# A change to a kernel

A Trainium2 kernel in Tile for eight cores. Each change is traced through the code before it is run; then its result is given, and at the end why.

## The inputs

From the reference program:

~~~python
D_MODEL = 2048
BATCH = 1
SEQ = 512
DEPTH = 2
HEAD_DIM = 128
GRID_W = 64
NA_HEADS = 6
NA_WIN_H = 8
NA_WIN_W = 16
DN_HEADS = 6
DN_CONV = 5
DN_CHUNK = 64
MEM_HEADS = 4
MEM_LEN = 256
DIFF_HEADS = 6
DIFF_VDIM = 2 * HEAD_DIM
Q_BLOCK = 128
ROPE_THETA = 10000.0
EPS = 1e-6
N_EVEN = (DEPTH + 1) // 2
N_ODD = DEPTH // 2
NA_W = NA_HEADS * HEAD_DIM
DN_W = DN_HEADS * HEAD_DIM
MEM_W = MEM_HEADS * HEAD_DIM
DIFF_W = DIFF_HEADS * DIFF_VDIM
MIX_W = NA_W + DN_W + MEM_W
EVEN_IN = 4 * NA_W + 4 * DN_W + 4 * DN_HEADS + 2 * MEM_W
ODD_IN = 4 * DIFF_W + 2 * MEM_W
kernel_name = 'hybrid_grid_encoder_block'
_drawn_inputs = setup_float32
def setup_float32(seed: int = 0) -> dict:
    key = jax.random.key(0)
    keys = iter(jax.random.split(key, 40))
    def nrm(shape, scale):
        return jax.random.normal(next(keys), shape, jnp.float32) * scale
    def gain(shape):
        return 1.0 + nrm(shape, 0.05)
    D = D_MODEL
    return {
        'x': nrm((BATCH, SEQ, D), 1.0),
        'mem': nrm((BATCH, MEM_LEN, D), 1.0),
        'mem_norm_g': gain((D,)),
        'e_ln_g': gain((N_EVEN, D)),
        'e_w_in': nrm((N_EVEN, D, EVEN_IN), D ** -0.5),
        'e_w_mem_kv': nrm((N_EVEN, D, 2 * MEM_W), D ** -0.5),
        'e_w_out': nrm((N_EVEN, MIX_W, D), MIX_W ** -0.5),
        'na_q_norm': gain((N_EVEN, HEAD_DIM)),
        'na_k_norm': gain((N_EVEN, HEAD_DIM)),
        'na_rpb': nrm((N_EVEN, NA_HEADS, 2 * NA_WIN_H - 1, 2 * NA_WIN_W - 1), 0.1),
        'dn_conv_w': nrm((N_EVEN, DN_CONV, 3 * DN_W), DN_CONV ** -0.5),
        'dn_a_log': jnp.log(jax.random.uniform(next(keys), (N_EVEN, 2, DN_HEADS), jnp.float32, 1.0, 16.0)),
        'dn_dt_bias': nrm((N_EVEN, 2, DN_HEADS), 0.1),
        'dn_out_norm': gain((N_EVEN, HEAD_DIM)),
        'e_mem_q_norm': gain((N_EVEN, HEAD_DIM)),
        'e_mem_k_norm': gain((N_EVEN, HEAD_DIM)),
        'o_ln_g': gain((N_ODD, D)),
        'o_w_in': nrm((N_ODD, D, ODD_IN), D ** -0.5),
        'o_w_mem_kv': nrm((N_ODD, D, 2 * MEM_W), D ** -0.5),
        'o_w_out': nrm((N_ODD, MIX_W, D), MIX_W ** -0.5),
        'df_q_norm': gain((N_ODD, HEAD_DIM)),
        'df_k_norm': gain((N_ODD, HEAD_DIM)),
        'df_lambda': nrm((N_ODD, 4, HEAD_DIM), 0.1),
        'df_subln': gain((N_ODD, DIFF_VDIM)),
        'o_mem_q_norm': gain((N_ODD, HEAD_DIM)),
        'o_mem_k_norm': gain((N_ODD, HEAD_DIM)),
    }
def setup_float32(seed=0):
    import zlib
    import numpy as np
    out = dict(_drawn_inputs(seed))
    spreads = {}
    factors = {'mem_norm_g': 8.0,
     'na_q_norm': 8.0,
     'na_k_norm': 8.0,
     'na_rpb': 8.0,
     'dn_dt_bias': 8.0,
     'dn_out_norm': 2.832,
     'e_mem_q_norm': 8.0,
     'e_mem_k_norm': 8.0,
     'df_q_norm': 3.924,
     'df_k_norm': 3.598,
     'df_subln': 12.436,
     'o_mem_q_norm': 8.0,
     'o_mem_k_norm': 8.0}
    for name, (base, spread) in spreads.items():
        noise = np.random.default_rng([zlib.crc32(name.encode()), seed]).standard_normal(out[name].shape)
        drawn = base * np.exp(spread * noise) if base else spread * noise
        out[name] = __import__('jax').numpy.asarray(drawn.astype(out[name].dtype))
    for name, factor in factors.items():
        out[name] = (out[name] * factor).astype(out[name].dtype)
    return out
def setup_inputs():
    return {k: jnp.asarray(v).astype(jnp.bfloat16) for k, v in setup_float32(0).items()}
~~~

## The kernel

This version passes the check below. Parts that the changes do not touch are left out, as marked.

~~~python
import math
import contextlib
import numpy as np
import ml_dtypes
import concourse.bass as bass
from concourse.replica_groups import get_cc_xor_peer_info
from concourse import mybir
BF = mybir.dt.bfloat16
F32 = mybir.dt.float32
HF = mybir.dt.float16
AF = mybir.ActivationFunctionType
OP = mybir.AluOpType
AX = mybir.AxisListType
EPS = 1e-6
NW = (0, 0, 66, 14)
D, T, HD = 2048, 512, 128
NEG = -1e30
SC = HD ** -0.5
LAM_INIT = 0.8 - 0.6 * math.exp(-0.3 * 1)
# ... lines 20 to 135 left out
class _Order:
# ... lines 137 to 141 left out
    def run(self, gens):
        q = [[g, []] for g in gens]
        while q:
            pick, best = None, None
            for e in q:
                if any(isinstance(n, str) and n not in self.ev for n in e[1]):
                    continue
                r = max([self.c.ready(n) for n in e[1] if not isinstance(n, str)] + [0.0])
                if r <= self.c.free["pe"] + 0.1:
                    pick = e
                    break
                if best is None or r < best[0]:
                    best = (r, e)
            if pick is None:
                pick = best[1]
            try:
                y = next(pick[0])
                pick[1] = list(y) if isinstance(y, (list, tuple)) else [y]
            except StopIteration:
                q.remove(pick)
def kernel(tc, ins, outs):
# ... lines 163 to 165 left out
    PE, V, A, G, SP = [_Eng(e, n, clk) for e, n in ((nc.tensor, "pe"), (nc.vector, "v"), (nc.scalar, "a"), (nc.gpsimd, "g"), (nc.sync, "sp"))]
# ... lines 167 to 171 left out
    d_uf = nc.inline_tensor(C["uf"], name="c_uf")
    d_sel = nc.inline_tensor(C["sel"], name="c_sel")
    d_coh = nc.inline_tensor(C["coh"], name="c_coh")
    pid = nc.partition_id()
# ... lines 176 to 178 left out
    w0 = kview(ins["e_w_in"][0])
# ... lines 180 to 184 left out
    with es:
        cp = es.enter_context(tc.sbuf_pool(name="cp", bufs=1))
# ... lines 187 to 190 left out
        def psf(tag="ps", shape=(128, 512), dt=F32):
            t_ = ps.tile(list(shape), dt, name="pst_" + tag, tag=tag, bufs=NB[tag])
            h = hist[tag]
            nm = t_[:].tensor.name
            if len(h) >= NB[tag]:
                h.sort(key=lambda k: clk.last.get(k, 1e9))
                clk.tm[nm] = clk.last.get(h.pop(0), 0.0) + 0.1
            h.append(nm)
            return t_
        def pst16(tag="ps"):
            return psf(tag, (128, 1024), HF)
        xr = cp.tile([128, 4, D], BF, name="xr")
        hx = cp.tile([128, 8, 2 * T + 8], HF, name="hx")
        W2 = cp.tile([128, 16, 4, 256], BF, name="W2")
        mixall = cp.tile([128, 8, 2, T], HF, name="mixall")
        hT2 = hx
        mine2 = cp.tile([128, 2 * T + 8], HF, name="mine2")
        mine = mine2[:, 0:2 * T].rearrange("p (a f) -> p a f", a=2)
        x1b = cp.tile([128, 2, T], HF, name="x1b")
        xown = cp.tile([128, 4, 256], BF, name="xown")
        oall = hx[:].bitcast(BF).rearrange("p r f -> p (r f)")[:, 0:8192].rearrange("p (t r f) -> p t r f", t=4, r=8)
        Wo = [xr[:, 2 * i:2 * i + 2, :].rearrange("p b d -> p (b d)").rearrange("p (k f) -> p k f", k=16) for i in range(2)]
        cbf = cp.tile([128, C["cbf"].shape[1]], BF, name="cbf")
        cmk = cp.tile([128, 512], BF, name="cmk")
        chf = cp.tile([128, C["chf"].shape[1]], HF, name="chf")
        cid = cp.tile([128, 128], BF, name="cid")
        idf = cp.tile([128, 128], F32, name="idf")
        uf = cp.tile([128, 4, 128], F32, name="uf")
        sel = cp.tile([128, 6], F32, name="sel")
        rowsE = cp.tile([16, 128], BF, name="rowsE")
        rowsA = cp.tile([37, 128], BF, name="rowsA")
        rowsB = cp.tile([11, 128], BF, name="rowsB")
        coh = cp.tile([62, 191], BF, name="coh")
        rp = cp.tile([16, 62], BF, name="rp")
        cols = cp.tile([128, 64], F32, name="cols")
# ... lines 226 to 230 left out
        identh = cp.tile([128, 128], HF, name="identh")
        ident = identh[:]
        hh = pid % 6
        xb = x.rearrange("(b p) d -> p b d", p=128)
        abv = cp.tile([128, 2, 12], BF, name="abv")
        V.memset(rp[:], 0.0)
        SP.dma_start(out=cid[:], in_=d_cid[:, :])
        for cb in range(4):
            SP.dma_start(out=xr[:, :, cb * 512:(cb + 1) * 512], in_=xb[:, :, cb * 512:(cb + 1) * 512])
        G.dma_start(out=sel[:], in_=d_sel[bass.ds(pid, 1), :, :].rearrange("c p n -> (c p) n"))
        G.dma_start(out=abv[:, 0, :], in_=ins["dn_a_log"][0].rearrange("a b -> (a b)").partition_broadcast(128))
        G.dma_start(out=abv[:, 1, :], in_=ins["dn_dt_bias"][0].rearrange("a b -> (a b)").partition_broadcast(128))
        A.dma_start(out=rowsE[:], in_=ins["e_ln_g"][0].rearrange("(k p) -> k p", p=128))
# ... lines 244 to 248 left out
        rpb = ins["na_rpb"][0][bass.ds(hh, 1), :, :].rearrange("h r e -> (h r) e")
        for j in (1, 0, 2):
            row(A, rowsA, 16, f"conv{j}", ins["dn_conv_w"][0][:, bass.ds(hh * 128 + j * 768, 128)], 5)
        row(A, rowsA, 16, "mem_g", ins["mem_norm_g"].rearrange("(k p) -> k p", p=128), 16)
        for nm in ["na_q_norm", "na_k_norm", "dn_out_norm", "e_mem_q_norm", "e_mem_k_norm", "o_mem_k_norm"]:
            row(G, rowsA, 16, nm, ins[nm][:, :], 1)
        G.dma_start(out=rp[0:15, 0:31], in_=rpb)
        G.dma_start(out=rp[1:16, 31:62], in_=rpb)
        G.dma_start(out=coh[:], in_=d_coh[:, :])
        for nm in ["df_q_norm", "df_k_norm", "o_mem_q_norm"]:
            row(G, rowsB, 53, nm, ins[nm][:, :], 1)
        row(G, rowsB, 53, "subln", ins["df_subln"][0].rearrange("(k p) -> k p", p=128), 2)
        row(G, rowsB, 53, "lam", ins["df_lambda"][0], 4)
        row(G, rowsB, 53, "o_ln", ins["o_ln_g"][0].rearrange("(c k p) -> c k p", p=128, k=2)[bass.ds(pid, 1), :, :].rearrange("c k p -> (c k) p"), 2)
        ones = cp.tile([128, 128], BF, name="ones")
        V.memset(ones[:], 1.0)
        epsT = cp.tile([128, 1], F32, name="epsT")
        V.memset(epsT[:], EPS)
        lnsc = cp.tile([128, 1], F32, name="lnsc")
# ... lines 268 to 270 left out
        G.tensor_copy(out=idf[:], in_=identb)
        tp = psf("ps", (128, 1024), BF)
        PE.transpose(tp[:, :16], rowsE[:, :], identb[:16, :16])
        V.tensor_copy(cols[:, 0:16], tp[:, :16])
        def col(name, k=0):
            return cols[:, R[name] + k:R[name] + k + 1]
# ... lines 277 to 283 stand in the diff
            if eng is A:
                A.activation(junk[:], src, AF.Square, accum_out=ss[:, hf, tb:tb + 1])
            else:
                V.scalar_tensor_tensor(out=junk[:], in0=src, scalar=1.0, in1=src, op0=OP.mult, op1=OP.mult, accum_out=ss[:, hf, tb:tb + 1])
        def xpose(xt, k, nb, tags=TAGS):
            p = psf(tags[k % len(tags)], (128, 1024), BF)
            for b in range(nb):
                PE.transpose(p[:, b * 128:(b + 1) * 128], xt[:, b, k * 128:(k + 1) * 128], identb)
            return p[:, :nb * 128]
        rcT = cp.tile([128, 4], F32, name="rcT")
# ... lines 294 to 300 stand in the diff
            V.tensor_copy(rcb[:, :nb, :], rc_[:].unsqueeze(2).to_broadcast([128, nb, 128]))
            return rc_, rcb
        def rowbc(rcb, nb, nm):
            pr = psf("iv")
            for tb in range(nb):
                PE.matmul(pr[:, tb * 128:(tb + 1) * 128], lhsT=rcb[:, tb, :], rhs=ident, start=(tb == 0), stop=(tb == nb - 1))
            Rb_ = cp.tile([128, nb * 128], F32, name="Rb" + nm) if nb == 2 else RbT
            A.copy(Rb_[:], pr[:, :nb * 128])
            return Rb_
        def xprep():
# ... lines 311 to 323 stand in the diff
            V.tensor_copy(cols[:, 16:53], tp[:, :37])
            for i, nm in enumerate(["na_q_norm", "e_mem_q_norm"]):
                V.tensor_scalar(out=gs[:, i:i + 1], in0=col(nm), scalar1=SC, scalar2=None, op0=OP.mult)
        def proj(wslice, hs, n=T, tag="pj", ko=range(16)):
            m = 16 * len(hs)
            yield [wslice(0)]
            p = psf(tag)
# ... lines 331 to 335 left out
        def rms_bc(srcs, n, count, bias_exp=None, dt=F32, sc=0.25, tg=("f32", 4)):
            sqs_ = []
            for s in srcs:
                sq = wk.tile([128, T], HF, name="sq", bufs=2) if tg[0] == "f32" else wk.tile([128, T], HF, name="sq", tag="sqd", bufs=1)
                A.activation(sq[:, :n], s, AF.Square, scale=sc)
                sqs_.append(sq)
            yield [sq[:] for sq in sqs_]
            p = psf()
# ... lines 344 to 346 left out
            A.activation(l[:, :n], p[:, :n], AF.Ln, scale=1.0 / (count * sc * sc), bias=epsT[:])
            r = l if dt == F32 else wk.tile([128, T], dt, name="rbcb", bufs=1)
            if bias_exp is None:
                A.activation(r[:, :n], l[:, :n], AF.Exp, scale=-0.5)
            else:
                A.activation(r[:, :n], l[:, :n], AF.Exp, scale=-0.5, bias=bias_exp)
            return r
        def silu_to(dst, src, gain=None, tg=("f32", 4)):
            e = wk.tile([128, T], F32, name="sge", tag=tg[0], bufs=tg[1])
            A.activation(e[:], src, AF.Exp, scale=-1.0)
            A.activation(e[:], e[:], AF.Ln, bias=1.0)
            A.activation(e[:], e[:], AF.Exp, scale=-1.0)
# ... lines 359 to 370 left out
        def softmax(sp, n, dst, mul=None):
            m = wk.tile([128, 1], F32, name="smm", bufs=4)
            V.tensor_reduce(out=m[:], in_=sp, axis=AX.X, op=OP.max, negate=True)
            e = wk.tile([128, T], HF, name="sme", bufs=3)
            s = wk.tile([128, 1], F32, name="sms", bufs=4)
            A.activation(e[:, :n], sp, AF.Exp, bias=m[:], accum_out=s[:])
# ... lines 377 to 387 left out
        gs = cp.tile([128, 3], F32, name="gs")
# ... lines 389 to 397 left out
        def mem_kv(ly, mTs, rm, Rm, Wk, Wv, KT, Vm):
# ... lines 399 to 401 left out
            for mb in range(2):
                p = psf("pj")
                for k in range(16):
                    PE.matmul(p[:, :256], lhsT=mTs[0](k)[:, mb * 128:(mb + 1) * 128], rhs=Wv[:, k, :], start=(k == 0), stop=(k == 15))
                    if k % 4 == 3 and k < 15:
                        yield []
                A.activation(Vm[:, mb, :], p[:, :256], AF.Copy, scale=rm[:, mb:mb + 1])
        def mem_attn(groups, qT, sg, KT, Vm):
# ... lines 410 to 412 left out
            def finish():
                a, qb, gi, Pt = pend.pop(0)
                ga, qbs, dst, cb = groups[gi]
                transpose_probs(Pt, 2, PTs[gi], qb - qbs[0])
                if qb == qbs[-1]:
# ... lines 418 to 420 left out
                    op = psf("iv")
# ... lines 422 to 424 left out
                    if cb:
                        cb()
            for a, qb, gi in steps:
                if gi not in PTs:
                    PTs[gi] = wk.tile([128, 4, T], HF, name="PT")
                sp = psf("sc")
# ... lines 431 to 439 left out
        KT2 = cp.tile([128, 2, 256], HF, name="KT2")
        Vm2 = cp.tile([128, 2, 256], HF, name="Vm2")
        def keep_warm(src, n):
            if n == 0:
                return
            p = psf("sc")
            for _ in range(n):
                PE.matmul(p[:], lhsT=src[:, 0:128], rhs=src, start=True, stop=True)
        with tc.If(pid < 6) as cmp:
            with tc.sbuf_pool(name="a0", bufs=1) as ap:
                Wj = {}
                mixw = mixall[:].bitcast(BF).rearrange("p r a f -> p (r a f)").rearrange("p (i k n) -> p i k n", i=4, k=16)
                def ldw(nm, j):
                    if len(Wj) in (1, 2, 3, 4):
                        Wj[nm] = mixw[:, len(Wj) - 1]
# ... lines 455 to 466 stand in the diff
                for j in range(4):
                    SP.dma_start(out=W2[:, :, j, :], in_=w2[:, :, bass.ds(pid * 256 + j * 1536, 256)])
                SP.dma_start(out=chf[:], in_=d_chf[:, :])
                T2 = ap.tile([128, 16, 64], BF, name="T2")
                def gen_t2():
                    yield [cbf[:], rp[:], coh[:]]
                    tp = psf("ps", (128, 1024), BF)
                    PE.transpose(tp[:62, :16], rp[:, :], identb[:16, :16])
                    rpT = ap.tile([62, 16], BF, name="rpT")
                    V.tensor_copy(rpT[:], tp[:62, :16])
                    yield [rpT[:]]
                    for e8 in range(2):
                        pb = psf()
                        for e in range(32):
                            ee = e8 * 32 + e
                            PE.matmul(pb[:].rearrange("p (e r) -> p e r", r=16)[:, e, :], lhsT=coh[:, 63 - ee:191 - ee], rhs=rpT[:], start=(e == 0), stop=(e == 31))
                        V.tensor_tensor(out=T2[:, :, e8 * 32:(e8 + 1) * 32].rearrange("p r e -> p e r"), in0=pb[:].rearrange("p (e r) -> p e r", r=16),
                                        in1=cmask[:, e8 * 32:(e8 + 1) * 32].unsqueeze(2).to_broadcast([128, 32, 16]), op=OP.add)
# ... lines 485 to 491 stand in the diff
                    ab = ap.tile([128, 4], F32, name="ab")
# ... lines 493 to 498 stand in the diff
                    G.memset(cpad[j][:], 0.0)
                rcx, rcb = rstd(ssx, 4, "x")
                H = [H2]
                S = _Order(clk)
                rbx = {}
                raw = [ap.tile([128, T], HF, name=f"raw{j}") for j in range(3)]
# ... lines 505 to 508 left out
                vt = ap.tile([128, 4, 128], HF, name="vt")
                ba = ap.tile([128, 4, 24], F32, name="ba")
# ... lines 511 to 520 left out
                def dconv(nm, j):
# ... lines 522 to 524 left out
                    p2 = psf()
                    for t in range(5):
                        PE.matmul(p2[:], lhsT=dg[:, j * 5 + t, :], rhs=cpad[j][:, t:t + T], start=(t == 0), stop=(t == 4))
                    silu_to(raw[j][:], p2[:])
                def tok(src_, dst_):
                    p = pst16()
                    for b in range(4):
# ... lines 532 to 544 stand in the diff
                    bs = ap.tile([128, 4, 4], F32, name="bs")
                    V.tensor_reduce(out=bs[:].rearrange("p b t -> p (b t)"), in_=tmp[:], axis=AX.X, op=OP.add)
                    A.activation(beta[:], bs[:, :, 0:2], AF.Exp, scale=-1.0)
                    V.tensor_scalar(out=beta[:], in0=beta[:], scalar1=1.0, scalar2=None, op0=OP.add)
                    V.reciprocal(beta[:], beta[:])
                    V.tensor_scalar(out=nbeta[:], in0=beta[:], scalar1=-1.0, scalar2=None, op0=OP.mult)
                    z = ap.tile([128, 4, 2], F32, name="z")
                    V.tensor_tensor(out=z[:], in0=bs[:, :, 2:4], in1=ab[:, 2:4].unsqueeze(1).to_broadcast([128, 4, 2]), op=OP.add)
                    az = ap.tile([128, 4, 2], F32, name="az")
                    V.scalar_tensor_tensor(out=az[:], in0=z[:], scalar=-1.0, in1=z[:], op0=OP.mult, op1=OP.max)
                    A.activation(az[:], az[:], AF.Exp, scale=-1.0)
                    A.activation(az[:], az[:], AF.Ln, bias=1.0)
                    V.scalar_tensor_tensor(out=z[:], in0=z[:], scalar=0.0, in1=az[:], op0=OP.max, op1=OP.add)
                    g = ap.tile([128, 4, 2], F32, name="g")
                    V.scalar_tensor_tensor(out=g[:], in0=z[:], scalar=-1.0, in1=ea[:].unsqueeze(1).to_broadcast([128, 4, 2]), op0=OP.mult, op1=OP.mult)
                    gbs = []
                    for d in range(2):
                        gb = ap.tile([128, 4, 128], F32, name=f"gb{d}", tag=("A1" if d == 0 else "R1"))
                        G.tensor_copy(out=gb[:], in_=g[:, :, d].unsqueeze(2).to_broadcast([128, 4, 128]))
                        gbs.append(gb)
                    yield [g[:]]
                    pc = psf()
                    for d in range(2):
                        PE.matmul(pc[:, d * 4:d * 4 + 4], lhsT=uf[:, d, :], rhs=g[:, :, d], start=(d == 0), stop=(d == 1))
                    V.tensor_copy(Gc[:].rearrange("p d b -> p (d b)"), pc[:, :8])
                    pgs = []
                    yield [gbs[0][:], uf[:]]
                    for d in range(2):
                        gb = gbs[d]
                        pg = psf("iv")
                        for b in range(4):
                            PE.matmul(pg[:, b * 128:(b + 1) * 128], lhsT=gb[:, b, :], rhs=uf[:, d, :], start=(b == 0), stop=False, skip_group_check=True)
                        eg = ap.tile([128, T], HF, name=f"egb{d}", tag="B", bufs=6)
                        A.activation(eg[:], pg[:], AF.Exp)
# ... lines 579 to 582 left out
                    for d in range(2):
                        gb, pg = gbs[d], pgs[d]
                        yield [EGB[d][:]]
                        un = uf[:, 2 + d, :]
                        for b in range(4):
                            PE.matmul(pg[:, b * 128:(b + 1) * 128], lhsT=un, rhs=gb[:, b, :], start=False, stop=(b == 3), skip_group_check=True)
                        for kind in (0, 1):
                            ex = wk.tile([128, 4, 128], F32, name="ex", tag="f32", bufs=4)
                            V.scalar_tensor_tensor(out=ex[:], in0=pg[:].rearrange("p (b i) -> p b i", b=4), scalar=0.0,
                                                   in1=msk[:, kind * 2 + d, :].unsqueeze(1).to_broadcast([128, 4, 128]),
                                                   op0=(OP.min if kind == 0 else OP.max), op1=OP.add)
                            t_ = ap.tile([128, 4, 128], HF, name=f"E{kind}{d}", tag="B", bufs=6)
                            A.activation(t_[:], ex[:], AF.Exp, scale=(1.0 if kind == 0 else -1.0))
                            (ET if kind == 0 else E).append(t_)
                    A.activation(ge[:], Ge[:], AF.Exp)
                    V.tensor_tensor(out=kds[:], in0=Ge[:], in1=Gc[:], op=OP.subtract)
                    A.activation(kds[:], kds[:], AF.Exp)
                    A.activation(bg[:], Gc[:], AF.Exp)
# ... lines 601 to 606 stand in the diff
                    for j in (1, 0, 2):
                        for t in range(5):
                            G.tensor_scalar(out=dg[:, j * 5 + t, :], in0=identb, scalar1=col(f"conv{j}", t), scalar2=None, op0=OP.mult)
                    yield [rcb[:]]
                    rbx[0] = rowbc(rcb, 4, "x")
                    yield from dconv("dk", 1)
                    rk = yield from rms_bc([raw[1][:]], T, 1.0, dt=HF, sc=1.0)
# ... lines 614 to 616 left out
                    S.set("kt")
                    yield ["E"]
                    pm = psf()
# ... lines 620 to 630 left out
                    for d in range(2):
                        DTp.append(psf("iv"))
                        for b in range(4):
                            PE.matmul(DTp[d][:, b * 128:(b + 1) * 128], lhsT=ident, rhs=ident, start=(b == 0), stop=(b == 3), skip_group_check=True)
                    for l in range(7):
                        Ps = []
                        for d in range(2):
                            yield [Am[d][:]] if l == 0 else [DTs[d][:]]
                            pp = psf()
# ... lines 640 to 643 left out
                            V.tensor_tensor(out=P_[:], in0=pp[:].rearrange("p (b i) -> p b i", b=4),
                                            in1=lvm[:, l, d, :].unsqueeze(1).to_broadcast([128, 4, 128]), op=OP.mult)
                            Ps.append(P_)
                        for d in range(2):
                            if l > 0:
# ... lines 649 to 653 left out
                                nD = ap.tile([128, T], HF, name=f"D{d}", bufs=2)
# ... lines 655 to 659 left out
                        for d in range(2):
                            P_ = Ps[d]
                            yield [P_[:]] + ([] if l == 0 else [Ds[d][:]])
                            for b in range(4):
                                s_ = slice(b * 128, (b + 1) * 128)
                                PE.matmul(DTp[d][:, s_], lhsT=(ident if l == 0 else Ds[d][:, s_]), rhs=P_[:, b, :], start=False, stop=(b == 3), skip_group_check=True)
# ... lines 666 to 669 left out
                    S.set("inv")
                def gen_dk2():
# ... lines 672 to 674 left out
                    for d in range(2):
                        uw = ap.tile([128, 4, 256], HF, name=f"uw{d}", tag=("A" if d == 0 else "A1"))
                        yield [DTs[d][:], RHS[d][:]]
                        for hf in range(2):
                            p = psf()
                            for bb in range(2):
                                b = hf * 2 + bb
                                PE.matmul(p[:, bb * 256:(bb + 1) * 256], lhsT=DTs[d][:, b * 128:(b + 1) * 128], rhs=RHS[d][:, b, :], start=(bb == 0), stop=(bb == 1))
                            if hf == 0:
# ... lines 684 to 708 left out
                    for step in range(3):
# ... lines 710 to 725 left out
                        if step == 0:
                            for b in range(4):
                                for d in range(2):
                                    PE.matmul(op[:, b * 128:(b + 1) * 128], lhsT=UW[d][:, b, 0:128], rhs=qkT[d][:, b, :], start=first, stop=False, skip_group_check=True)
                                    first = False
                        for d, n2, S_ in new:
                            yield [S_[:], PT_[d][:]]
                            PE.matmul(op[:, n2 * 128:(n2 + 1) * 128], lhsT=S_[:], rhs=PT_[d][:, n2 * 128:(n2 + 1) * 128], start=False,
                                      stop=(step == 2 and d == 1), skip_group_check=True)
                    rdn = yield from rms_bc([op[:]], T, HD, sc=1.0, tg=("dnt", 1))
# ... lines 736 to 739 left out
                def gen_dqv():
                    yield from dconv("dq", 0)
                    rq = yield from rms_bc([raw[0][:]], T, 1.0, bias_exp=lnsc[:], dt=HF, sc=1.0)
                    V.tensor_tensor(out=qhT[:], in0=raw[0][:], in1=rq[:], op=OP.mult)
                    yield ["E", "kt", qhT[:]]
                    pq = psf()
                    for b in range(4):
                        s_ = slice(b * 128, (b + 1) * 128)
                        PE.matmul(pq[:, s_], lhsT=khT[:, s_], rhs=qhT[:, s_], start=(b == 0), stop=(b == 3))
                    for d in range(2):
                        t_ = ap.tile([128, 4, 128], HF, name=f"qkT{d}")
                        V.tensor_tensor(out=t_[:].rearrange("p b i -> p (b i)"), in0=pq[:], in1=ET[d][:].rearrange("p b i -> p (b i)"), op=OP.mult)
                        qkT.append(t_)
                        t_ = ap.tile([128, T], HF, name=f"qdT{d}")
                        G.tensor_tensor(out=t_[:], in0=qhT[:], in1=EGB[d][:], op=OP.mult)
                        qdT.append(t_)
                    S.set("q")
                def gen_dv():
                    yield from dconv("dv", 2)
                    yield ["E", "kt", raw[2][:]]
                    tok(raw[2][:], vv)
                    for d in range(2):
                        rh = ap.tile([128, 4, 256], HF, name=f"rhs{d}", tag=f"R{d}")
                        kd = ap.tile([128, 4, 128], HF, name=f"kd{d}")
                        G.tensor_tensor(out=rh[:, :, 0:128], in0=vv[:], in1=beta[:, :, d].unsqueeze(2).to_broadcast([128, 4, 128]), op=OP.mult)
                        G.tensor_tensor(out=rh[:, :, 128:256], in0=kt[:], in1=bg[:, d, :].unsqueeze(2).to_broadcast([128, 4, 128]), op=OP.mult)
                        G.tensor_tensor(out=kd[:], in0=kt[:], in1=kds[:, d, :].unsqueeze(2).to_broadcast([128, 4, 128]), op=OP.mult)
                        RHS.append(rh); KD.append(kd)
                    S.set("rhs")
                qT = ap.tile([128, T], HF, name="naq")
                kT = ap.tile([128, T], HF, name="nak")
                def gen_nq():
                    yield from qknorm(lambda k: Wj["nq"][:, k, :], H, rbx, gs[:, 0:1], qT[:])
                    S.set("nq")
                def gen_na():
                    yield from qknorm(lambda k: Wj["nk"][:, k, :], H, rbx, col("na_k_norm"), kT[:])
                    S.set("nk")
                    yield ["nq", "nk", "t2", qT[:], kT[:], T2[:]]
                    PT = wk.tile([128, 4, T], HF, name="PT")
                    prev = []
                    for qb in range(4):
                        sp = psf("sc")
                        PE.matmul(sp[:], lhsT=qT[:, qb * 128:(qb + 1) * 128], rhs=kT[:], start=True, stop=False)
                        PE.matmul(sp[:], lhsT=identb, rhs=T2[:, 7 - 2 * qb:15 - 2 * qb, :].rearrange("p a b -> p (a b)"), start=False, stop=True)
                        Pt = wk.tile([128, T], HF, name="Pt", bufs=3)
                        softmax(sp[:], T, Pt[:])
                        prev.append((Pt, qb))
                        if qb:
                            yield [prev[0][0][:]]
                            pt_, q_ = prev.pop(0)
                            transpose_probs(pt_, 4, PT, q_)
                    yield [prev[0][0][:]]
                    transpose_probs(prev[0][0], 4, PT, 3)
                    yield [PT[:]]
                    on = psf("sc")
                    for kb in range(4):
                        PE.matmul(on[:], lhsT=vt[:, kb, :], rhs=PT[:, kb, :], start=(kb == 0), stop=(kb == 3))
                    yield ["sgn"]
                    V.tensor_tensor(out=mine[:, 0, :], in0=on[:], in1=sgn[:], op=OP.mult)
                def gen_gt():
                    yield from gate(sgn[:], lambda k: Wj["ng"][:, k, :], H, rbx)
                    S.set("sgn")
# ... lines 802 to 808 stand in the diff
                c = pid % 2
                with tc.manual_schedule(engines=ORD):
                    xprep()
                    colsA()
                mr = ap.tile([128, 2, D], BF, name="mr")
                mb_ = mem.rearrange("(b p) d -> p b d", p=128)
                SP.dma_start(out=mr[:], in_=mb_)
                Wq = ap.tile([128, 16, 256], BF, name="mWq", tag="mW", bufs=4)
                Wg = ap.tile([128, 16, 256], BF, name="mWg", tag="mW", bufs=4)
                SP.dma_start(out=Wq[:], in_=w0[:, :, bass.ds(c * 256 + 6168, 256)])
                SP.dma_start(out=Wg[:], in_=w0[:, :, bass.ds(c * 256 + 6680, 256)])
                Wkv = []
                for ly in range(2):
                    if ly == 0:
                        a_ = ap.tile([128, 16, 256], BF, name="mWk", tag="mW", bufs=4)[:]
                        b_ = ap.tile([128, 16, 256], BF, name="mWv", tag="mW", bufs=4)[:]
                    else:
                        a_, b_ = W2[:, :, 2, :], W2[:, :, 3, :]
                    SP.dma_start(out=a_, in_=wkv[ly][:, :, bass.ds(c * 256, 256)])
                    SP.dma_start(out=b_, in_=wkv[ly][:, :, bass.ds(c * 256 + 512, 256)])
                    Wkv.append((a_, b_))
                for j in range(2):
                    SP.dma_start(out=W2[:, :, j, :], in_=w2[:, :, bass.ds(c * 256 + 6144 + j * 512, 256)])
# ... lines 832 to 838 left out
                with contextlib.nullcontext():
                    rcx6, rcb = rstd(ssx, 4, "x6")
# ... lines 841 to 843 left out
                    def gen_prep():
                        yield [rcb[:]]
                        rbx6[0] = rowbc(rcb, 4, "x6")
                        S.set("rb")
                        for k in range(16):
                            yield []
                            p = xpose(xr, k, 4, TAGS[:3])
                            V.scalar_tensor_tensor(out=hlo[:, k, :], in0=p, scalar=col("e_ln", k), in1=H2(k), op0=OP.mult, op1=OP.subtract)
                        S.set("lo")
                        for tb in range(2):
                            for hf in range(2):
                                sumsq(mr, ssm, tb, hf, D // 2, A)
                        for k in range(16):
                            yield [mr[:]]
                            p = xpose(mr, k, 2, TAGS[:3])
                            A.activation(memT[:, k, :], p, AF.Copy, scale=col("mem_g", k))
                            V.scalar_tensor_tensor(out=memL[:, k, :], in0=p, scalar=col("mem_g", k), in1=memT[:, k, :], op0=OP.mult, op1=OP.subtract)
# ... lines 861 to 864 left out
                        S.set("mem")
                    S = _Order(clk)
                    H = [H2, lambda k: hlo[:, k, :]]
# ... lines 868 to 877 left out
                    def gen_g():
                        for a in range(2):
                            yield from gate(sg[:, a, :], lambda k: Wg[:, k, a * 128:(a + 1) * 128], H[:1], rbx6)
                        S.set("g")
# ... lines 882 to 884 left out
                    S.run([gen_prep(), gen_m(), gen_g()])
# ... lines 886 to 889 left out
        V.tensor_scalar(out=gs[:, 2:3], in0=col("o_mem_q_norm"), scalar1=SC, scalar2=None, op0=OP.mult)
        SP.dma_start(out=xown[:], in_=xb[:, :, bass.ds(pid * 256, 256)])
# ... lines 892 to 899 left out
        with tc.collective(replica_groups=GRP, shared_outs=[mixall[:]], sems=2) as cc0:
            for ai in range(2):
                cc0.remote_dma_broadcast_einops(mixall[:, :, ai, :], mine[:, ai, :], remote_sem=cc0.sems[ai], repeat="R p f -> S p R f")
# ... lines 903 to 908 left out
        with tc.collective(replica_groups=GRP, shared_outs=[hT2[:]], sems=3) as cc:
            pss = psf()
            sqs = []
            po = [psf("pj") for _ in range(2)]
            for a in range(2):
                for tb in range(4):
                    PE.matmul(po[a][:, tb * 128:(tb + 1) * 128], lhsT=xown[:, tb, a * 128:(a + 1) * 128], rhs=identb, start=(tb == 0), stop=False)
            for a in range(2):
# ... lines 917 to 922 left out
                cc.remote_dma_broadcast_einops(hT2[:, :, s_], mine2[:, s_], remote_sem=cc.sems[a], repeat="R p f -> S p R f")
                sq = wk.tile([128, T], BF, name="sq", bufs=2)
# ... lines 925 to 927 left out
            for tb in range(4):
                for a in range(2):
                    PE.matmul(pss[:, tb:tb + 1], lhsT=sqs[a][:, tb * 128:(tb + 1) * 128], rhs=ones[:, 0:1], start=(tb == 0 and a == 0), stop=(tb == 3 and a == 1))
            sqv = mine2[:, 2 * T:2 * T + 8].bitcast(BF)
            V.tensor_copy(sqv[:, 0:4], pss[:, 0:4])
            V.tensor_tensor(out=sqv[:, 4:8], in0=pss[:, 0:4], in1=sqv[:, 0:4], op=OP.subtract)
            cc.remote_dma_broadcast_einops(hT2[:, :, 2 * T:2 * T + 8], mine2[:, 2 * T:2 * T + 8], remote_sem=cc.sems[2], repeat="R p f -> S p R f")
# ... lines 935 to 939 left out
        def rstd1():
            rc8 = cp.tile([128, 2, 4], F32, name="rc8")
            V.tensor_reduce(out=rc8[:].rearrange("p a b -> p (a b)"), in_=hT2[:, :, 2 * T:2 * T + 8].bitcast(BF).rearrange("p r t -> p t r"), axis=AX.X, op=OP.add)
            return rstd(rc8, 4, "1")
        H = [H2]
        KO = list(range(0, 16, 2)) + list(range(1, 16, 2))
        with tc.collective(replica_groups=GRP, shared_outs=[mix1], sems=2) as cc2:
            def send(hf):
                cc2.remote_dma_broadcast_einops(mix1[:, hf], mine1[:, hf], remote_sem=cc2.sems[hf], repeat="R p a f -> S p R a f")
            with tc.If(pid >= 6) as cmp:
                with tc.sbuf_pool(name="b1", bufs=1) as ap:
# ... lines 951 to 954 left out
                    S = _Order(clk)
# ... lines 956 to 963 left out
                    def gen_g2():
                        for a in range(2):
                            yield from gate(sg[:, a, :], lambda k: W2[:, k, 1, a * 128:(a + 1) * 128], H, rb1, ko=KO)
                        S.set("g")
                    with contextlib.nullcontext():
                        S.run([gen_q(), gen_g2()])
                    keep_warm(mine1[:, 1, 0:2, :].rearrange("p a f -> p (a f)"), NW[2])
            with cmp.Else():
                with tc.sbuf_pool(name="b0", bufs=1) as ap:
                    lam = ap.tile([128, 2], F32, name="lam")
                    l0 = R["lam"]
# ... lines 975 to 985 stand in the diff
                    V.tensor_scalar(out=gsub[:], in0=cols[:, R["subln"]:R["subln"] + 2], scalar1=1.0 - LAM_INIT, scalar2=None, op0=OP.mult)
                    QK = [ap.tile([128, T], HF, name=f"QK{i}") for i in range(4)]
                    Vd = ap.tile([128, 4, 256], HF, name="Vd")
                    rc, rcb = rstd1()
                    rb1 = [None]
                    sg = ap.tile([128, 2, T], HF, name="dsg")
                    S = _Order(clk)
                    def qk_first(i):
                        if i == 2:
                            yield ["e0"]
                        p = psf("pj")
                        for n_, k in enumerate(KO):
                            PE.matmul(p[:], lhsT=W2[:, k, i // 2, (i % 2) * 128:(i % 2 + 1) * 128], rhs=H2(k), start=(n_ == 0), stop=(n_ == 15))
                            if n_ == 7:
                                S.set(f"e{i}")
# ... lines 1001 to 1006 stand in the diff
                        yield []
                        j, a = i // 2, i % 2
                        gcol = gq[:] if j == 0 else col("df_k_norm")
                        yb = ap.tile([128, T], HF, name="dyb", bufs=2)
                        yield from qknorm(lambda k: W2[:, k, j, a * 128:(a + 1) * 128], H, rb1, gcol, yb[:], ko=KO, pre=(qk_first(i) if i in (0, 2) else None))
                        yield [yb[:]]
                        pp = psf()
                        PE.matmul(pp[:], lhsT=perm, rhs=yb[:], start=True, stop=True)
                        t1 = ap.tile([128, T], HF, name="rt1", bufs=2)
                        G.tensor_tensor(out=t1[:], in0=yb[:], in1=cosT, op=OP.mult)
                        t2 = ap.tile([128, T], HF, name="rt2", bufs=2)
                        V.tensor_tensor(out=t2[:], in0=pp[:], in1=sinT, op=OP.mult)
                        V.tensor_tensor(out=QK[i][:], in0=t1[:], in1=t2[:], op=OP.add)
                        S.set(f"qk{i}")
                    def gen_v():
                        for a in range(2):
                            yield from gate(sg[:, a, :], lambda k: W2[:, k, 3, a * 128:(a + 1) * 128], H, rb1, gsub[:, a:a + 1], ko=KO)
                        S.set("g")
                        for b in range(4):
                            p = psf("pj")
                            for k in range(16):
                                PE.matmul(p[:, :256], lhsT=H2(k)[:, b * 128:(b + 1) * 128], rhs=W2[:, k, 2, :], start=(k == 0), stop=(k == 15))
                                if k % 4 == 3 and k < 15:
                                    yield []
                            A.activation(Vd[:, b, :], p[:, :256], AF.Copy, scale=rc[:, b:b + 1])
                        S.set("v")
                    PTh = [wk.tile([128, 4, T], HF, name="PT") for _ in range(2)]
                    def gen_att():
                        yield ["qk0", "qk1", "qk2", "qk3"] + [t_[:] for t_ in QK]
                        prev = []
                        for qb in range(5):
                            if qb < 4:
                                es_ = []
                                for m in range(2):
                                    sp = psf("sc")
                                    PE.matmul(sp[:], lhsT=QK[m][:, qb * 128:(qb + 1) * 128], rhs=QK[2 + m][:], start=True, stop=True)
                                    es_.append(softmax(sp[:], T, None, mul=(None if m == 0 else nlam[:])))
# ... lines 1044 to 1046 left out
                                V.scalar_tensor_tensor(out=Pt[:], in0=e1[:], scalar=s1[:], in1=e0[:], op0=OP.mult, op1=OP.add)
                                prev.append((Pt, qb))
                            if qb > 0:
# ... lines 1050 to 1052 left out
                                if q_ % 2:
                                    S.set(f"pt{q_ // 2}")
                    def gen_out(h):
                        yield ["v", f"pt{h}", PTh[h][:]]
                        hs_ = slice(h * 256, (h + 1) * 256)
                        po = psf("iv")
                        for a in range(2):
                            for kb in range(4):
                                PE.matmul(po[:, a * 256:(a + 1) * 256], lhsT=Vd[:, kb, a * 128:(a + 1) * 128], rhs=PTh[h][:, kb, 0:256],
                                          start=(kb == 0 and a == 0), stop=(kb == 3), skip_group_check=True)
                        r = yield from rms_bc([po[:, 0:256], po[:, 256:512]], 256, 256)
                        y = wk.tile([128, T], F32, name="dy", tag="f32", bufs=4)
                        V.tensor_tensor(out=y[:].rearrange("p (a f) -> p a f", a=2), in0=po[:].rearrange("p (a f) -> p a f", a=2),
                                        in1=r[:, 0:256].unsqueeze(1).to_broadcast([128, 2, 256]), op=OP.mult)
# ... lines 1067 to 1069 left out
                    with contextlib.nullcontext():
                        S.run([gen_out(0), gen_out(1), gen_att(), qk_one(0), qk_one(2), qk_one(1), qk_one(3), gen_v()])
                    keep_warm(mine1[:, 0, 0:2, :].rearrange("p a f -> p (a f)"), NW[3])
            for hf in range(2):
                cc2.wait_inc(cc2.sems[hf], 16, acquire=[mix1[:, hf]])
        om = xown
        with tc.collective(replica_groups=GRP, shared_outs=[oall], sems=4) as cc:
            for tb in range(4):
                s_ = slice(tb * 128, (tb + 1) * 128)
                hf, o_ = tb // 2, (tb % 2) * 128
                p = psf("pj")
# ... lines 1081 to 1091 left out
            for arm in tc.SwitchCoreId([ET_.Pool], n=256):
                me = arm.logical % 8
                to0 = [get_cc_xor_peer_info(arm.logical - me + r, r, node_id_4=arm.node_id_4) for r in range(8)]
                if me == 0:
                    cc.wait_entry_barrier(synchronizes=[oall])
                    inc = sum(bin(to0[r].peer_dma_mask).count("1") for r in range(1, 8))
                    for tb in range(4):
                        cc.wait_inc(cc.sems[tb], inc, acquire=[oall[:, tb, 1:8, :]])
                else:
                    for tb in range(4):
                        cc.remote_dma(oall[:, tb, me, :], om[:, tb, :], remote_sem=cc.sems[tb], pid=to0[me].peer_pid,
# ... lines 1103 to 1111 left out
~~~

## The check

Each version is built for the chip and then run in the instruction-level simulator with its race detector on. The run must end, and the outputs must be finite and agree with the reference within bounds. A version can fail by a data race, a semaphore race, a deadlock, NaN or inf, wrong values, a read of memory that it has not written, or a refusal by the build. The simulator fills memory that was never written with NaN and refuses most reads of bytes that still belong to an earlier tile. Tile gives a tile its slot at its first write; tiles of one tag take their slots in the order in which the code first writes them, while other ready work may be reordered; a deadlock over slots is found when the kernel is built.

## Change 1, to the kernel above

~~~diff
--- before.py
+++ after.py
@@ -277,7 +277,7 @@
         def H2(k):
             return hx[:, k // 2, (k % 2) * T:(k % 2 + 1) * T]
         TAGS = ["iv", "ps", "sc", "pj"]
-        ssx = cp.tile([128, 2, 4], F32, name="ssx")
+        ssx = cp.tile([128, 4, 4], F32, name="ssx")
         def sumsq(xt, ss, tb, hf, n, eng):
             junk = wk.tile([128, n], BF, name="junk", tag="f32", bufs=4)
             src = xt[:, tb, hf * n:(hf + 1) * n]
@@ -294,7 +294,7 @@
         RbT = cp.tile([128, T], F32, name="RbT")
         def rstd(ss, nb, nm):
             rc_ = cp.tile([128, nb], F32, name="rc" + nm) if nb == 2 else rcT
-            V.tensor_tensor(out=rc_[:], in0=ss[:, 0, :], in1=ss[:, 1, :], op=OP.add)
+            V.tensor_reduce(out=rc_[:], in_=ss[:].rearrange("p c t -> p t c"), axis=AX.X, op=OP.add)
             A.activation(rc_[:], rc_[:], AF.Ln, scale=1.0 / D, bias=epsT[:])
             A.activation(rc_[:], rc_[:], AF.Exp, scale=-0.5)
             rcb = wk.tile([128, 4, 128], HF, name="rcb", tag="f32", bufs=4)
@@ -311,13 +311,12 @@
             for cb in range(4):
                 for k in range(cb * 4, cb * 4 + 4):
                     p = xpose(xr, k, 4)
-                    if k % 2:
+                    if k % 4 == 3:
                         A.activation(H2(k), p, AF.Copy, scale=col("e_ln", k))
                     else:
                         V.tensor_scalar(out=H2(k), in0=p, scalar1=col("e_ln", k), scalar2=None, op0=OP.mult)
-            for tb in range(4):
-                for hf in range(2):
-                    sumsq(xr, ssx, tb, hf, D // 2, A if tb % 2 else V)
+                for tb in range(4):
+                    sumsq(xr, ssx, tb, cb, 512, V if tb == 3 else A)
         def colsA():
             tp = psf("ps", (128, 1024), BF)
             PE.transpose(tp[:, :37], rowsA[:, :], identb[:37, :37])
@@ -455,12 +454,13 @@
                     else:
                         Wj[nm] = ap.tile([128, 16, 128], BF, name="W" + nm, tag="Wj", bufs=3)[:]
                     SP.dma_start(out=Wj[nm], in_=w0[:, :, bass.ds(pid * 128 + j * 768, 128)])
+                Wba = ap.tile([128, 16, 24], BF, name="Wba")
+                Wv = ap.tile([128, 16, 128], BF, name="Wv")
+                SP.dma_start(out=Wba[:], in_=w0[:, :, 6144:6168])
+                ldw("dk", 5)
                 SP.dma_start(out=uf[:, 0:2], in_=d_uf[:, :, :])
-                Wv = ap.tile([128, 16, 152], BF, name="Wv")
-                SP.dma_start(out=Wv[:, :, 128:152], in_=w0[:, :, 6144:6168])
-                SP.dma_start(out=Wv[:, :, 0:128], in_=w0[:, :, bass.ds(pid * 128 + 2 * 768, 128)])
-                ldw("dk", 5)
                 SP.dma_start(out=cmk[:], in_=d_cmk[:, :])
+                SP.dma_start(out=Wv[:], in_=w0[:, :, bass.ds(pid * 128 + 2 * 768, 128)])
                 SP.dma_start(out=cbf[:], in_=d_cbf[:, :])
                 for nm, j in [("dq", 4), ("dv", 6), ("nq", 0), ("nk", 1), ("ng", 3), ("dg", 7)]:
                     ldw(nm, j)
@@ -485,7 +485,6 @@
                     S.set("t2")
                 with tc.manual_schedule(engines=ORD):
                     xprep()
-                    V.tensor_scalar(out=uf[:, 2:4, :], in0=uf[:, 0:2, :], scalar1=-1.0, scalar2=None, op0=OP.mult)
                     tmp2 = ap.tile([128, 4, 6], F32, name="batmp2")
                     V.tensor_tensor(out=tmp2[:], in0=abv[:].rearrange("p a (t h) -> p (a t) h", h=6),
                                     in1=sel[:].unsqueeze(1).to_broadcast([128, 4, 6]), op=OP.mult)
@@ -493,6 +492,7 @@
                     V.tensor_reduce(out=ab[:], in_=tmp2[:], axis=AX.X, op=OP.add)
                     ea = ap.tile([128, 2], F32, name="ea")
                     A.activation(ea[:], ab[:, 0:2], AF.Exp)
+                G.tensor_scalar(out=uf[:, 2:4, :], in0=uf[:, 0:2, :], scalar1=-1.0, scalar2=None, op0=OP.mult)
                 dg = ap.tile([128, 15, 128], BF, name="dg", tag="A")
                 cpad = [ap.tile([128, T + 4], HF, name=f"cpad{j}") for j in range(3)]
                 for j in range(3):
@@ -532,13 +532,12 @@
                         PE.transpose(p[:, b * 128:(b + 1) * 128], src_[:, b * 128:(b + 1) * 128], ident)
                     V.tensor_copy(dst_[:].rearrange("p b c -> p (b c)"), p[:, :512])
                 def gen_gates():
-                    yield [Wv[:]]
+                    yield [Wba[:]]
+                    p = psf("sc")
                     for b in range(4):
-                        p = psf("iv" if b % 2 else "sc")
                         for k in range(16):
-                            PE.matmul(p[:, :152], lhsT=H2(k)[:, b * 128:(b + 1) * 128], rhs=Wv[:, k, :], start=(k == 0), stop=(k == 15))
-                        A.activation(vt[:, b, :], p[:, :128], AF.Copy, scale=rcx[:, b:b + 1])
-                        V.tensor_scalar(out=ba[:, b, :], in0=p[:, 128:152], scalar1=rcx[:, b:b + 1], scalar2=None, op0=OP.mult)
+                            PE.matmul(p[:, b * 24:(b + 1) * 24], lhsT=H2(k)[:, b * 128:(b + 1) * 128], rhs=Wba[:, k, :], start=(b == 0 and k == 0), stop=(k == 15), skip_group_check=True)
+                    V.tensor_tensor(out=ba[:], in0=p[:, 0:96].rearrange("p (b n) -> p b n", b=4), in1=rcx[:].unsqueeze(2).to_broadcast([128, 4, 24]), op=OP.mult)
                     tmp = ap.tile([128, 16, 6], F32, name="batmp")
                     V.tensor_tensor(out=tmp[:], in0=ba[:].rearrange("p b (t h) -> p (b t) h", h=6),
                                     in1=sel[:].unsqueeze(1).to_broadcast([128, 16, 6]), op=OP.mult)
@@ -601,6 +600,15 @@
                     V.tensor_tensor(out=bg[:], in0=bg[:], in1=beta[:].rearrange("p b d -> p d b"), op=OP.mult)
                     S.set("E")
                 fin = []
+                def gen_nv():
+                    yield [Wv[:]]
+                    p = psf("sc")
+                    for b in range(4):
+                        for k in range(16):
+                            PE.matmul(p[:, b * 128:(b + 1) * 128], lhsT=H2(k)[:, b * 128:(b + 1) * 128], rhs=Wv[:, k, :], start=(b == 0 and k == 0), stop=(k == 15), skip_group_check=True)
+                            if k % 8 == 7:
+                                yield []
+                    V.tensor_tensor(out=vt[:], in0=p[:].rearrange("p (b n) -> p b n", b=4), in1=rcx[:].unsqueeze(2).to_broadcast([128, 4, 128]), op=OP.mult)
                 def gen_dk():
                     yield [rowsA[:]]
                     colsA()
@@ -802,7 +810,7 @@
                     yield from gate(sgd[:], lambda k: Wj["dg"][:, k, :], H, rbx, col("dn_out_norm"))
                     S.set("sgd")
                 with contextlib.nullcontext():
-                    S.run([gen_dk(), gen_gates(), gen_dqv(), gen_dv(), gen_nq(), gen_t2(), gen_na(), gen_dk2(), gen_gt()])
+                    S.run([gen_dk(), gen_gates(), gen_dqv(), gen_nv(), gen_dv(), gen_nq(), gen_t2(), gen_na(), gen_dk2(), gen_gt()])
                 keep_warm(mine[:, 1, :], NW[1])
         with cmp.Else():
             with tc.sbuf_pool(name="a1", bufs=1) as ap:
@@ -975,11 +983,7 @@
                     V.tensor_tensor(out=lam[:], in0=cols[:, l0:l0 + 4:2], in1=cols[:, l0 + 1:l0 + 4:2], op=OP.mult)
                     onef = ap.tile([128, 128], F32, name="onef")
                     V.memset(onef[:], 1.0)
-                    pl = psf()
-                    PE.matmul(pl[:, 0:2], lhsT=onef[:], rhs=lam[:], start=True, stop=True)
-                    A.activation(lam[:], pl[:, 0:2], AF.Exp)
                     nlam = ap.tile([128, 1], F32, name="nlam")
-                    V.scalar_tensor_tensor(out=nlam[:], in0=lam[:, 1:2], scalar=-LAM_INIT, in1=lam[:, 0:1], op0=OP.add, op1=OP.subtract)
                     gq = ap.tile([128, 1], F32, name="gq")
                     V.tensor_scalar(out=gq[:], in0=col("df_q_norm"), scalar1=SC, scalar2=None, op0=OP.mult)
                     gsub = ap.tile([128, 2], F32, name="gsub")
@@ -1001,6 +1005,10 @@
                                 yield ["e2"]
                                 if i == 0:
                                     rb1[0] = rowbc(rcb, 4, "1")
+                                pl = psf()
+                                PE.matmul(pl[:, 0:2], lhsT=onef[:], rhs=lam[:], start=True, stop=True)
+                                A.activation(lam[:], pl[:, 0:2], AF.Exp)
+                                V.scalar_tensor_tensor(out=nlam[:], in0=lam[:, 1:2], scalar=-LAM_INIT, in1=lam[:, 0:1], op0=OP.add, op1=OP.subtract)
                         yield []
                         return p
                     def qk_one(i):
~~~

### Trace

1. The hunks in order:
 - `ssx` grows from `[128, 2, 4]` to `[128, 4, 4]` fp32 in pool `cp`.
 - `rstd` replaces the two-slice add by a `tensor_reduce` over the chunk axis.
 - `xprep` moves `sumsq` inside the `cb` loop with n=512; the engine splits for copies and squares change.
 - `Wv [128,16,152]` splits into `Wba [128,16,24]` and `Wv [128,16,128]`; the SP DMA order changes.
 - The negation `uf[:, 2:4]` leaves V in the manual schedule and goes to G after it.
 - `gen_gates` uses one "sc" bank, columns 0 to 95, and no longer writes `vt`.
 - `gen_nv` is new: one "sc" bank, 512 columns, yields inside, writes `vt`. It joins the `S.run` list.
 - The lambda block (`pl`, `A.activation(lam...)`, `nlam`) leaves the straight-line part of "b0" and enters `qk_first`, tag "ps".

2. Do all 16 columns of `ssx` get written, with the right ranges? The call is `sumsq(xr, ssx, tb, cb, 512, ...)`, with source `xt[:, tb, hf * n:(hf + 1) * n]`. For cb=0, tb=0 it reads columns 0:512 and writes `ss[:, 0, 0]`; cb=2, tb=1 reads 1024:1536; cb=3, tb=3 reads 1536:2048 and writes `ss[:, 3, 3]`. That covers all 2048 columns once. `rstd` reduces `p c t -> p t c` over c, giving [128, 4]. For `rc8 [128,2,4]` the same view is [128,4,2], the old sum. For `ssm`, the callers write hf 0..1 and tb 0..1. The reduction is along the free dimension on V, which is where that engine reduces. Closed.

3. Is the space changed? `Wv` was 16·152·2 = 4864 B; now 16·24·2 + 16·128·2 = 768 + 4096 = 4864 B. `ssx` gains 32 B. `junk` of 512 bf16 needs 1024 B in a tag that already holds 2048 B fp32 tiles. No meaningful growth.

4. Is `uf[:, 2:4]` written before its first read? The G instruction is traced before `S.run`, and the reader is `un = uf[:, 2 + d, :]` inside `gen_gates`. Its source `uf[:, 0:2]` comes from the SP DMA traced earlier. Both operands are SBUF, so the PSUM ban on GpSimd is not touched. Tile supplies the wait. Closed.

5. Does the packed bank in `gen_gates` accumulate correctly? Only b=0, k=0 has `start=True`. By the Trainium skill's PSUM page, that clears the written-bits of the whole bank over the written quadrants; M=128 gives all four. For b=1, k=0 the columns 24:48 have clear bits, so the matmul overwrites; k=1..15 add. The last, b=3, covers 72:96. The V multiply reads `p[:, 0:96]`, one PSUM input and one SBUF input `rcx`, broadcast over n. Correct.

6. `gen_nv` has the same shape with 128-column slices: b=0 is 0:128, b=2 is 256:384, b=3 is 384:512, exactly one bank of 512 fp32. Matmuls traced at its yields go to other tiles, hence to other banks, since two live tiles never share one. `vt` receives `p[:]` times `rcx`, the old scaling. Closed for values.

7. Is `vt` written before `gen_na` reads it? `gen_nv` sets no event, and before it reads `vt`, `gen_na` waits only on "nq", "nk", "t2" and data. What holds it back is order. `Wv` is loaded before `cbf`, "nq" and "nk" on SP; "t2" needs `cbf[:]` and "nk" needs its weight. In `_Order.run` the first ready entry is taken, and `gen_nv` stands ahead of `gen_nq`, `gen_t2` and `gen_na`. After `[Wv[:]]` it only yields `[]`, so it is always ready. If nothing is ready, the smallest ready time wins, which favours the earlier load if the clock follows queue order. The clock code is left out, so this closes only by that expectation, not by an explicit event.

8. Can the "sc" slot held across `gen_nv`'s yields block PE? The other "sc" users here are `gen_gates`, whose tile is filled without a yield, and `gen_na`, which stands behind. `NB` is left out. By step 7's ordering, `gen_na` does not interleave, and the `Wba` load precedes `Wv`, so gates should take its tile first. No cycle appears.

9. Where exactly does the lambda block now stand? In `qk_first`, `S.set(f"e{i}")` is under `if n_ == 7:`. `yield ["e2"]`, `if i == 0:` and `pl = psf()` are all at that same depth; `rb1[0] = rowbc(rcb, 4, "1")` alone is one level deeper. So the four lambda lines are not guarded by `i == 0`. How many times do they run? `pre=(qk_first(i) if i in (0, 2) else None)` builds two generators, i=0 and i=2. Each reaches n_=7 once. The block therefore runs twice.

10. Does the order let both finish? i=0 traces k entries n_=0..7, sets "e0" and waits for "e2". i=2 waits for "e0", traces n_=0..7, sets "e2" and yields on it. Both then resume; neither blocks. The "ps" tile `pl` is separate from the open "pj" groups, so the accumulations are intact.

11. Is running it twice harmless? `lam` is both input and output: `PE.matmul(pl[:, 0:2], lhsT=onef[:], rhs=lam[:], ...)` and then `A.activation(lam[:], pl[:, 0:2], AF.Exp)`.
 - First run: `lam` holds per-partition products of `df_lambda`, whose entries have scale 0.1 and no factor in `factors`. The sum over 128 partitions has spread about 0.01·sqrt(128) = 0.11. After Exp every partition holds about 1.0 in each column, roughly 0.8 to 1.25. `nlam` is right here.
 - Second run: the ones matmul sums 128 equal values, giving about 128·1.0. Exp of about 128 exceeds the fp32 range, which ends near exp(88.7). To stay finite, 128·e^s must be below 88.7, so s < -0.367, more than three spreads down. Both columns become inf.
 - Then `nlam` = (inf - LAM_INIT) - inf = NaN.

12. Is the damaged `nlam` the one used? Its reader is `softmax(..., mul=(None if m == 0 else nlam[:]))` in `gen_att`, which waits for "qk0" to "qk3". "qk0" and "qk2" are set only after `qknorm` has run its `pre` generator to the end, so both executions precede the first read in program order. Tile's dependencies keep that order. The result scales `e1` into `Pt` and goes into `mine1`, which is broadcast to the cores.

13. Weighing: step 11 is certain under either resumption order, since the second execution always reads the first one's exponentials. The missing event of step 7 is only possible, and the printed priorities argue against it. The build has no ground to refuse a second write to `lam`. The forecast is that the run builds and inf, then NaN, appears in the differential-attention lambda on cores 0 to 5.

Verdict before the run: it produces NaN or inf (chance of passing: 3 in 100).

### Result

The version produced NaN or inf.

~~~text
concourse.bass_interp.WorkerFailure: Worker process crashed during simulation: 1 (exit code 1), 2 (exit code 1), 3 (exit code 1), 4 (exit code 1), 5 (exit code 1), 6 (exit code 1)
Worker 1 raised bass_rust.NonfiniteError: dt.float32@pst_ps_2695_set:[[512, 128], [1, 2]]_acted has 256 nonfinite elements, 100%
(The other workers' errors are in this exception's `raised`, and on stderr.)
~~~

## Trying a fix

Step 11 found this. `pst_ps` with `[[512, 128], [1, 2]]` is `pl[:, 0:2]`, and 256 elements are 128 partitions times 2 columns, all nonfinite after Exp. Six workers match `pid < 6`. The block must run once, so it belongs under `if i == 0:`.

~~~diff
--- before.py
+++ after.py
@@ -1006,8 +1006,8 @@
                                 if i == 0:
                                     rb1[0] = rowbc(rcb, 4, "1")
-                                pl = psf()
-                                PE.matmul(pl[:, 0:2], lhsT=onef[:], rhs=lam[:], start=True, stop=True)
-                                A.activation(lam[:], pl[:, 0:2], AF.Exp)
-                                V.scalar_tensor_tensor(out=nlam[:], in0=lam[:, 1:2], scalar=-LAM_INIT, in1=lam[:, 0:1], op0=OP.add, op1=OP.subtract)
+                                    pl = psf()
+                                    PE.matmul(pl[:, 0:2], lhsT=onef[:], rhs=lam[:], start=True, stop=True)
+                                    A.activation(lam[:], pl[:, 0:2], AF.Exp)
+                                    V.scalar_tensor_tensor(out=nlam[:], in0=lam[:, 1:2], scalar=-LAM_INIT, in1=lam[:, 0:1], op0=OP.add, op1=OP.subtract)
                         yield []
                         return p
~~~

With the four lines under `if i == 0:`, only `qk_first(0)` overwrites `lam`, so Exp sees a sum near 0.1 in size and `nlam` is finite. `gen_att` waits for "qk0", so the write still precedes the read. No tile or space is added, and one "ps" tile fewer is taken. The remaining risk is a fault that the NaN hid: `vt` has no event between `gen_nv` and `gen_na`, or the outputs could miss their bounds. This looks unlikely. Chance of passing: 88 in 100.

The patched version passed the check.

The run confirms that one execution of the lambda block gives finite outputs within the bounds, and that nothing else in the change fails the check; the patched version was not run on a chip. The patch cures the fault and gives up no part of the change: the block still stands in `qk_first`. Writing the Exp to a tile other than `lam` would also mend it, since a second execution would then repeat the same result.

## Why change 1 failed

The rule comes from the code: an instruction block that overwrites its own input with a value from which a further execution gives another result, as `A.activation(lam[:], pl[:, 0:2], AF.Exp)` does, may be executed only once for each fresh input. Before the change the block stood in the straight-line part of "b0", outside any generator, so it ran once.

On a chip the same instructions would run twice, so this is harm and not a checker's objection: even if Exp saturated at a huge finite value, `nlam` would be wrong (not run).

The trace in hindsight. The forecast was right, by the right cause. Steps 9 and 11 decided it. Recounted: 0.01·sqrt(128) = 0.113, ln(88.7/128) = -0.367, 3.2 spreads away, and 4864 B on both sides of the `Wv` split all hold. The result shows that both columns overflow; the run very likely stopped at the second Exp, before the NaN in `nlam` was reached. Steps 7 and 8 leaned on the left-out clock and `NB`. The patched version keeps `gen_nv` without an event, so the order doubted in step 7 stands there too and passed in the simulator. Its pass also closes the packed banks of steps 5 and 6 for the check.

To carry over. When one-off code moves into a generator that is instantiated for several indices, compare its indentation with the guard above it and count the executions, above all where an instruction overwrites its own input, as `lam` does here.
